# A change to a kernel

A Trainium2 kernel in Tile. Each change is traced through the code before it is run; then its result is given, and at the end why.

## The inputs

From the reference program:

~~~python
D_MODEL = 1024
BATCH = 1
SEQ = 256
DEPTH = 2
N_EVEN = (DEPTH + 1) // 2
N_ODD = DEPTH // 2
GLA_HEADS = 4
GLA_DK = 64
GLA_DV = 128
GLA_GATE_RANK = 16
GLA_GATE_TAU = 16.0
GLA_CHUNK = 64
DSA_HEADS = 4
DSA_HEAD_DIM = 128
IDX_HEADS = 8
IDX_DIM = 64
DSA_TOPK = 256
POOL_WINDOWS = (2, 4, 8, 16)
POOL_GROUPS = 4
POOL_CH = 128
SB_HEADS = 4
SB_HEAD_DIM = 128
BLOCK_Q = 128
ROPE_THETA = 10000.0
NORM_EPS = 1e-6
D_FF = ((8 * D_MODEL + 3 * 256 - 1) // (3 * 256)) * 256
AB_SPLITS = (GLA_HEADS * GLA_DK, GLA_HEADS * GLA_DK, GLA_HEADS * GLA_DV, GLA_GATE_RANK,
             GLA_HEADS * GLA_DV,
             DSA_HEADS * DSA_HEAD_DIM, DSA_HEADS * DSA_HEAD_DIM, DSA_HEADS * DSA_HEAD_DIM,
             IDX_HEADS * IDX_DIM, IDX_DIM, IDX_HEADS)
AB_IN = sum(AB_SPLITS)
D_MIX_AB = GLA_HEADS * GLA_DV + DSA_HEADS * DSA_HEAD_DIM
CD_SPLITS = (POOL_GROUPS * POOL_CH, SB_HEADS * SB_HEAD_DIM, SB_HEADS * SB_HEAD_DIM,
             SB_HEADS * SB_HEAD_DIM)
def setup_inputs(seed=0):
    out = dict(first_inputs(seed))
    for name, value in second_inputs(seed + 1).items():
        if name != "x":
            out[name + "_2"] = value
    return out
def setup_inputs(seed=0):
    import zlib
    import numpy as np
    out = dict(_drawn_inputs(seed))
    spreads = {}
    factors = {'gla_gate_b': 8.0,
     'dsa_q_norm': 5.413,
     'dsa_k_norm': 6.76,
     'sb_q_norm': 5.036,
     'sb_k_norm': 4.875,
     'lambda_q1_2': 6.035,
     'lambda_k1_2': 5.227,
     'lambda_q2_2': 2.91,
     'attn_subln_g_2': 4.968,
     'ffn_norm_g_2': 4.506,
     'final_norm_g_2': 2.716}
    for name, (base, spread) in spreads.items():
        noise = np.random.default_rng([zlib.crc32(name.encode()), seed]).standard_normal(out[name].shape)
        drawn = base * np.exp(spread * noise) if base else spread * noise
        out[name] = __import__('jax').numpy.asarray(drawn.astype(out[name].dtype))
    for name, factor in factors.items():
        out[name] = (out[name] * factor).astype(out[name].dtype)
    return out
~~~

## The kernel

This version passes the check below. Parts that the changes do not touch are left out, as marked.

~~~python
from contextlib import ExitStack, contextmanager
import numpy as np
import concourse.bass as bass
import concourse.tile as tile
from concourse import mybir
from concourse._compat import with_exitstack
F32 = mybir.dt.float32
F32R = mybir.dt.float32r
I32 = mybir.dt.int32
AF = mybir.ActivationFunctionType
ALU = mybir.AluOpType
AX = mybir.AxisListType
PSUM = bass.MemoryType.PSUM
P = 128
D = 1024
KD = 8
S = 256
DFF = 2816
KF = DFF // P
NEXP = 16
CAP = 34
NM = 16
L2 = S + NM
# ... lines 24 to 27 left out
def _constants():
# ... lines 29 to 53 left out
    for which, names in enumerate((("ident", "lt", "ones", "rot", "iota1", "sel4"),
# ... lines 55 to 59 left out
        arrs.append(np.concatenate([np.asarray(parts[n], np.float32) for n in names], axis=1))
# ... lines 61 to 64 left out
    t = np.arange(S)
    band = np.zeros((4, S, S), np.float32)
# ... lines 67 to 80 left out
NROW = 768
def _pack(v):
# ... lines 83 to 97 left out
    rows = [a["gla_out_norm"][0], a["dsa_q_norm"][0], a["dsa_k_norm"][0], a["attn_subln_g_2"][0],
            a["lambda_q1_2"][0], a["lambda_k1_2"][0], a["lambda_q2_2"][0], a["lambda_k2_2"][0]]
    out["rows"] = np.concatenate([x.reshape(-1) for x in rows])
    out["ada0"] = a["ada_w"][0, :, :5120].reshape(KD, P, 5, 2, 512).transpose(2, 3, 1, 0, 4)
# ... lines 102 to 109 left out
    out["gate"] = np.concatenate([a["gla_gate_up"][0], a["gla_gate_b"]], axis=0)
# ... lines 111 to 124 left out
    out["cst"], out["cst1"], out["rope2"], out["band"] = CONST[0], CONST[1], ROPE2, BAND
    return {n: np.ascontiguousarray(x) for n, x in out.items()}
@with_exitstack
def tile_kernel(ctx: ExitStack, tc: tile.TileContext, A: dict, out: bass.AP, dbg=None):
    nc = tc.nc
    dbg = dbg or {}
    def dump(name, ap):
        if name in dbg:
            nc.gpsimd.dma_start(dbg[name], ap)
    def pool(name, bufs=1, **kw):
        return tc.tile_pool(name=name, bufs=bufs, reuse_waits="tile", **kw)
    con = ctx.enter_context(tc.tile_pool(name="con", bufs=1))
    small = ctx.enter_context(tc.tile_pool(name="small", bufs=4))
    xT = con.tile([P, KD, L2], F32, name="xT")
# ... lines 139 to 144 left out
    csts = [cst0, None]
    def C(n):
        which, o, w = COFF[n]
        return csts[which][:, o:o + w]
# ... lines 149 to 155 left out
    def rstd_of(ss, n, width, gain=None, parts=P):
        m = small.tile([P, 8], F32, name="rs_m")
        nc.vector.tensor_scalar(m[:parts, :n], ss, 1.0 / width, EPS, op0=ALU.mult, op1=ALU.add)
# ... lines 159 to 164 left out
    def squares(ps, sqp, ntok, col=0, first=True, tag="nt", bufs=5, atag="sqa", abufs=1):
        c0 = NM if ntok == 2 else 0
        acc = sqp.tile([P, L2 - c0], F32, name="sqa", tag=atag, bufs=abufs)
        sqs = [acc]
        def mm(t, start, stop):
            for i, (t0, n) in enumerate(TOK[:ntok]):
                nc.tensor.matmul(ps[:n, col + i:col + i + 1], t[:, t0 - c0:t0 - c0 + n], C("ones")[:, 0:1],
                                 start=start and i == 0, stop=stop, skip_group_check=True)
        def f(d):
            if d:
                sqs.append(sqp.tile([P, L2 - c0], F32, name="sq", tag=tag, bufs=bufs))
            nc.scalar.activation(sqs[d], xT[:, d, c0:], AF.Square)
            if 2 <= d < KD - 1:
                nc.vector.tensor_tensor(acc, acc, sqs[d - 1], ALU.add)
            if d == KD - 1:
                mm(acc, first, False)
                mm(sqs[d - 1], False, False)
                mm(sqs[d], False, True)
        return f
    def rstd_tok(ps, ntok, col=0):
        m = small.tile([P, 8], F32, name="rs_m")
        r = small.tile([P, 8], F32, name="rs_rt", bufs=2)
        if ntok == 3:
            nc.vector.memset(m[:, 2:3], 1.0)
            nc.vector.tensor_scalar(m[:NM, 2:3], ps[:NM, col + 2:col + 3], 1.0 / D, EPS, op0=ALU.mult, op1=ALU.add)
        nc.vector.tensor_scalar(m[:, :2], ps[:, col:col + 2], 1.0 / D, EPS, op0=ALU.mult, op1=ALU.add)
        nc.gpsimd.tensor_tensor(r[:, :ntok], m[:, :ntok], mhalf[:, :ntok], ALU.pow)
        return r
    def rstd_rows(r, R, ntok, pin=False):
        for i, (t0, n) in enumerate(TOK[:ntok]):
            m = nc.tensor.matmul(R[:, t0:t0 + n], r[:n, i:i + 1].to_broadcast([n, P]), ident[:n, :n], start=True,
                                 stop=True)
            if pin and i == 0:
                tc.keep_in_program_order(m)
    @contextmanager
    def behind(instrs):
        with ExitStack() as g:
            for ins in instrs or ():
                g.enter_context(tc.issue_after(ins))
            yield
    class Weights:
        def __init__(self, plan, load, wsp, ahead=2, depth=3):
            self.plan, self.load, self.wsp, self.ahead, self.depth = list(plan), load, wsp, ahead, depth
            self.raws, self.cur, self.q = [], [], []
            self.n, self.pend, self.bg, self.gate, self.hold, self.last = 0, [], [], None, False, None
        def fill(self):
            while self.plan and len(self.raws) < self.depth - 1:
                src, width = self.plan.pop(0)
                raw = self.load(src)
                self.raws.append([raw[:, o:o + width] for o in range(0, raw.shape[1], width)])
        def more(self):
            if not self.cur:
                self.fill()
                if not self.raws:
                    return False
                self.cur = self.raws.pop(0)
                self.fill()
            raw = self.cur.pop(0)
            n = raw.shape[1]
            hi = self.wsp.tile([P, 1024], F32R, name="whi")
            lo = self.wsp.tile([P, 1024], F32R, name="wlo")
            with behind(self.gate):
                a = nc.scalar.copy(hi[:, :n], raw)
                b = nc.vector.tensor_tensor(lo[:, :n], raw, hi[:, :n].bitcast(F32), ALU.subtract)
            self.gate, self.last = None, (a.ins, b.ins)
            self.q.append((hi[:, :n], lo[:, :n]))
            return True
        def later(self, fn, d=1):
            self.pend.append((self.n + d, fn))
# ... lines 234 to 248 left out
        def next(self):
            while len(self.q) < self.ahead + 1 and self.more():
# ... lines 251 to 253 left out
    def mm3(ps, xh, xl, wh, wl, first, last, **kw):
        nc.tensor.matmul(ps, xh, wh, start=first, stop=False, **kw)
        nc.tensor.matmul(ps, xh, wl, start=False, stop=False, **kw)
        nc.tensor.matmul(ps, xl, wh, start=False, stop=last, **kw)
    def mm3w(ps, xh, xl, wh, wl, first, last, **kw):
        nc.tensor.matmul(ps, wh, xh, start=first, stop=False, **kw)
        nc.tensor.matmul(ps, wh, xl, start=False, stop=False, **kw)
        nc.tensor.matmul(ps, wl, xh, start=False, stop=last, **kw)
    def run_block1():
        with ExitStack() as b1:
            adap = b1.enter_context(pool("adap", 2))
            hp = b1.enter_context(pool("hp", 1))
            rawp = b1.enter_context(pool("rawp", 5))
            b1p = b1.enter_context(pool("b1p", 1))
            psm = b1.enter_context(pool("psm", 4, space=PSUM))
            pst = b1.enter_context(pool("pst", 2, space=PSUM))
            psa = b1.enter_context(pool("psa", 2, space=PSUM))
            csts[1] = b1p.tile([P, CONST[1].shape[1]], F32, name="cst1")
            def load_raw(src):
                t = rawp.tile([P, 2048], F32, name="raw")
                v = t[:, :src.shape[1] * src.shape[2]]
                nc.sync.dma_start(v.rearrange("p (a b) -> p a b", a=src.shape[1]), src)
                return v
            TS = [slice(tt * P, (tt + 1) * P) for tt in range(2)]
            XC = slice(NM, L2)
            posi = b1p.tile([P, 2], I32, name="posi")
            rows = b1p.tile([P, NROW], F32, name="rows")
            gup = b1p.tile([17, S], F32, name="gup")
# ... lines 282 to 291 stand in the diff
            def halves(src):
                return [(src[:, k:k + 4], 1024) for k in (0, 4)]
            def pairs(src, n):
                return [(src[:, k:k + 2], 1024) for k in range(0, n, 2)]
            plan = [(A["abs"][:, k:k + 4], 688) for k in (0, 4)] + halves(A["abw"][0]) + [(A["abk"], 1024)]
            for i in range(1, 6):
                plan += halves(A["abw"][i])
            plan += pairs(A["abo"], KD)
            def ffn_plan(layer):
                return [c for j in range(DFF // 256) for c in halves(A["w1"][layer, j])] + pairs(A["w2"][layer], KF)
            plan += ffn_plan(0)
            for i in range(4):
                plan += halves(A["cdw"][i])
            plan += pairs(A["cdo"], KD) + ffn_plan(1) + [(A["win2"][0][:, :4], 1024)]
            W = Weights(plan, load_raw, wsp, depth=5)
            later = W.later
            def linear(hh, hl, width, evac):
                ps = [psm.tile([P, 512], F32, name="mm") for _ in range(2)]
                nk = 4 if width == 256 else 2
                for pc in range(KD // nk):
                    wh, wl = W.next()
                    for tt in range(2):
                        for q in range(nk):
                            k = pc * nk + q
                            sl = slice(q * width, (q + 1) * width)
                            mm3(ps[tt][:, :width], hh[:, k, TS[tt]], hl[:, k, TS[tt]], wh[:, sl], wl[:, sl],
# ... lines 318 to 320 left out
            def linear_out(act, nk, g, ntok):
                ps = [psm.tile([P, 2, S], F32, name="mm") for _ in range(4)]
# ... lines 323 to 328 left out
                for k in range(nk - 2):
                    W.hold = k >= nk - 8
                    it = [(k, *W.next())]
                    for d in range(KD):
                        run(it, d)
                it = [(k, *W.next()) for k in range(nk - 2, nk)]
                st = psa.tile([P, 512], F32, name="ps_st", tag="sa")
                sq = squares(st, b1p, ntok)
                for d in range(KD):
                    run(it, d)
                    nc.vector.scalar_tensor_tensor(xT[:, d, XC], ps[d // 2][:, d % 2], g[:, d:d + 1], xT[:, d, XC],
                                                   op0=ALU.mult, op1=ALU.add)
                    sq(d)
                return st
            csil = b1p.tile([P, KD], F32, name="csil")
            nc.scalar.activation(csil, V("c"), AF.Silu)
            crep = b1p.tile([P, KD, 32], F32, name="crep")
            nc.vector.tensor_copy(crep, csil[:, :, None].to_broadcast([P, KD, 32]))
            mod = {}
            def ada_cols(layer, part, pc):
                t = mod[layer, part] = b1p.tile([P, KD], F32, name=f"mod{layer}{part}")
                bias = V(f"ab{layer}")[:, part * 8:part * 8 + 8]
                nc.vector.tensor_tensor(t, pc, bias, ALU.add)
                if part in (1, 4):
                    w = V(f"{'mn' if part == 1 else 'fn'}{layer}")
                    nc.vector.scalar_tensor_tensor(t, t, 1.0, w, op0=ALU.add, op1=ALU.mult)
            def ada_half(pc, half, raws):
# ... lines 356 to 360 left out
                sa = b1p.tile([P, 512], F32, name="ada_sb", tag="ada_acc")
                nc.scalar.copy(sa, pa)
                for q in range(4):
                    nc.tensor.matmul(pc[:, half * 4 + q:half * 4 + q + 1], sa[:, q * P:(q + 1) * P],
                                     C("sel4"), start=True, stop=True)
            def ada_first(part, raws, between=None):
                pc = psa.tile([P, 512], F32, name="ps_ac", tag="sa")
                for half in range(2):
                    ada_half(pc, half, raws[half * 2:half * 2 + 2])
                    if half == 0 and between is not None:
                        between()
                ada_cols(0, part, pc[:, :8])
            def ada_pe(part):
                raws = []
                def load(half):
                    for k in (0, 4):
                        t = adap.tile([P, 2048], F32, name="raw_a")
                        nc.sync.dma_start(t.rearrange("p (a b) -> p a b", a=4), A["ada0"][part, half][:, k:k + 4])
                        raws.append(t)
                box = []
                def step(half):
                    if half == 0:
                        box.append(b1p.tile([P, KD], F32, name="ada_sums"))
                    pc = pst.tile([P, 512], F32, name="tr")
                    ada_half(pc, 0, raws[half * 2:half * 2 + 2])
                    nc.vector.tensor_copy(box[0][:, half * 4:half * 4 + 4], pc[:, :4])
                    if half == 0:
# ... lines 388 to 394 left out
            def ada_load():
                if ada_src:
                    l, p_, c = ada_src.pop(0)
                    t = adap.tile([P, 2048], F32, name="raw_a")
                    nc.sync.dma_start(t.rearrange("p (a b) -> p a b", a=2), A["ada"][l, p_, c])
                    ada_raw.append(t)
            def ada_step(layer, part, k, box):
                def f():
                    if k == 0:
                        box.append(b1p.tile([P, D], F32, name="ada_acc"))
# ... lines 405 to 408 left out
                    else:
                        nc.vector.scalar_tensor_tensor(acc, w, csil[:, k:k + 1], acc, op0=ALU.mult, op1=ALU.add)
# ... lines 411 to 422 left out
            W.bg += [None] * 7
            for p_ in (2, 3, 4):
                W.bg += ada_pe(p_)
            W.bg += [ada_load, ada_load]
            for l_, p_ in ada_parts:
                box = []
                for k in range(KD):
                    W.bg += [ada_step(l_, p_, k, box)] + [None] * (k in (1, 4, 7))
                W.bg.append(ada_sum(l_, p_, box))
            def need(layer, part):
                while (layer, part) not in mod:
                    W.background()
                return mod[layer, part]
            def norm_apply(R, layer, which, pre=None):
                a, b = need(layer, 1 if which == 0 else 4), need(layer, 0 if which == 0 else 3)
                hh = hp.tile([P, KD, S], F32R, name="hT_hi")
                hl = hp.tile([P, KD, S], F32R, name="hT_lo")
                for k in range(KD):
                    t = b1p.tile([P, S], F32, name="nt", bufs=5)
                    nc.vector.scalar_tensor_tensor(t, xT[:, k, XC], a[:, k:k + 1], R[:, XC], op0=ALU.mult, op1=ALU.mult)
                    i1 = nc.scalar.activation(hh[:, k], t, AF.Identity, bias=b[:, k:k + 1])
                    i2 = nc.vector.scalar_tensor_tensor(hl[:, k], t, b[:, k:k + 1], hh[:, k].bitcast(F32), op0=ALU.add,
                                                        op1=ALU.subtract)
                    if k == 1:
                        W.gate, W.hold = (i1.ins, i2.ins), False
                return hh, hl
            def norm_rows(st):
                r = rstd_tok(st, 2)
                R = psa.tile([P, 512], F32, name="ps_R", tag="sa")
                rstd_rows(r, R, 2)
                return R
            def half_mix(p, tags):
                return [p.tile([P, 4, S], F32R, name=f"mix_{t}", tag=t) for t in tags]
            def to_mixT(m, tt, src):
# ... lines 457 to 463 left out
                nc.vector.tensor_tensor(ml[:, :, TS[tt]], tr3, dst.bitcast(F32), ALU.subtract)
            def ffn(layer, st, ntok):
                R = norm_rows(st)
                hh, hl = norm_apply(R, layer, 1)
                with ExitStack() as fx:
                    gp = fx.enter_context(pool("gp", 1))
                    gh = gp.tile([P, KF, S], F32R, name="gT_hi")
                    gl = gp.tile([P, KF, S], F32R, name="gT_lo")
                    for j in range(DFF // 256):
                        ps = [psm.tile([P, 512], F32, name="mm") for _ in range(2)]
                        for pc in range(4):
                            wh, wl = W.next()
                            for ft in range(2):
                                for q in range(2):
                                    k = pc * 2 + q
                                    for u in range(2):
                                        sl = slice(q * 512 + u * 256 + ft * P, q * 512 + u * 256 + (ft + 1) * P)
                                        mm3w(ps[ft][:, u * 256:(u + 1) * 256], hh[:, k], hl[:, k], wh[:, sl], wl[:, sl],
                                             k == 0 and u == 0, k == KD - 1, skip_group_check=True)
                        for ft in range(2):
                            f = 2 * j + ft
                            sg = gp.tile([P, 256], F32, name="sg", bufs=2)
                            nc.scalar.activation(sg, ps[ft][:, :256], AF.Silu)
                            nc.vector.tensor_tensor(sg, ps[ft][:, 256:], sg, ALU.mult)
                            nc.scalar.copy(gh[:, f], sg)
                            nc.vector.tensor_tensor(gl[:, f], sg, gh[:, f].bitcast(F32), ALU.subtract)
                    return linear_out(lambda k: (gh[:, k], gl[:, k]), KF, need(layer, 5), ntok)
            def head_rstd(ps):
                ss = small.tile([P, 4], F32, name="hss")
                jk = b1p.tile([P, P], F32, name="junk")
                for h in range(4):
                    nc.scalar.activation(jk, ps[:, h * P:(h + 1) * P], AF.Square, accum_out=ss[:, h:h + 1])
                return rstd_of(ss, 4, 128)
# ... lines 497 to 502 stand in the diff
                for tt in range(2):
                    nc.vector.tensor_scalar(ang[:, tt], C("invf"), posf[:, tt:tt + 1], None, op0=ALU.mult)
                kk = mp.tile([P, 2, 64], F32, name="kk")
                nc.vector.tensor_scalar(kk, ang, 0.15915494309189535, 12582912.0, op0=ALU.mult, op1=ALU.add)
                nc.vector.tensor_scalar(kk, kk, -12582912.0, None, op0=ALU.add)
                c1, c2 = 6.28125, 0.0019350051879882812
                c3 = 6.283185307179586 - c1 - c2
                for cc in (c1, c2, c3):
                    nc.vector.scalar_tensor_tensor(ang, kk, -cc, ang, op0=ALU.mult, op1=ALU.add)
                nc.vector.tensor_scalar(ang, ang, 3.1415925, -3.1415925, op0=ALU.min, op1=ALU.max)
                sin = mp.tile([P, 2, 64], F32, name="sin")
                cos = mp.tile([P, 2, 64], F32, name="cos")
                nc.scalar.activation(sin, ang, AF.Sin)
                nc.scalar.activation(cos, ang, AF.Sin, scale=0.5)
                nc.vector.tensor_tensor(cos, cos, cos, ALU.mult)
                nc.vector.tensor_scalar(cos, cos, -2.0, 1.0, op0=ALU.mult, op1=ALU.add)
                tabs = {}
                ci = mp.tile([P, 2, 32], F32, name="ci")
                si = mp.tile([P, 2, 2, 32], F32, name="si")
                bias = mp.tile([P, P], F32, name="cbias")
                def tables():
                    for n in ("dq", "dk"):
                        w = row(n)
                        tcs = mp.tile([P, 2, 2, 64], F32, name=f"tc_{n}")
                        tsn = mp.tile([P, 2, 2, 64], F32, name=f"ts_{n}")
                        for h in range(2):
                            wh = w[:, None, h * 64:(h + 1) * 64].to_broadcast([P, 2, 64])
                            nc.vector.tensor_tensor(tcs[:, :, h], cos, wh, ALU.mult)
                            nc.vector.tensor_tensor(tsn[:, :, 1 - h], sin, wh, ALU.mult)
                        nc.vector.tensor_scalar(tsn[:, :, 0], tsn[:, :, 0], -1.0, None, op0=ALU.mult)
                        tabs[n] = (tcs, tsn)
                ev = cos.rearrange("p t (i two) -> p t i two", two=2)[:, :, :, 0]
                es = sin.rearrange("p t (i two) -> p t i two", two=2)[:, :, :, 0]
                nc.vector.tensor_copy(ci, ev)
# ... lines 537 to 568 stand in the diff
                gq = mp.tile([P, 2, S], F32, name="gq", tag="at")
                nc.gpsimd.memset(glT, 1.0)
                def ev_small(tt, ps):
                    nc.vector.tensor_scalar(iw[:, tt], ps[:, 64:72], (8 ** -0.5) * (64 ** -0.5), None, op0=ALU.mult)
                    gl_ = tp.tile([P, 16], F32, name="gl_")
                    nc.vector.tensor_copy(gl_, ps[:, 72:88])
                    nc.scalar.mul(gq[:, tt], ps[:, 88:344], 0.125)
                    ik2 = tp.tile([P, 2, 2, 32], F32, name="ik2")
                    m2 = tp.tile([P, 2, 32], F32, name="ikm")
                    pv = ps[:, :64].rearrange("p (h i) -> p h i", h=2)
                    nc.vector.tensor_tensor(ik2[:, 0], pv, ci[:, tt, None, :].to_broadcast([P, 2, 32]), ALU.mult)
                    for h in range(2):
                        nc.vector.tensor_tensor(m2[:, h], pv[:, 1 - h], si[:, tt, h], ALU.mult)
                    nc.vector.tensor_tensor(ik2[:, 0], ik2[:, 0], m2, ALU.add)
                    nc.vector.tensor_copy(ik2[:, 1], ik2[:, 0])
                    def t():
# ... lines 585 to 601 left out
                iqT = mp.tile([P, 4, S], F32, name="iqT")
# ... lines 603 to 605 left out
                ga = mp.tile([P, 2, S], F32, name="ga")
                dec = mp.tile([P, 2, 4], F32, name="dec")
                ee = mp.tile([P, 2, 2, S], F32, name="ee")
                ee2 = mp.tile([P, 2, 2, S], F32, name="ee2")
                e1, e2, e3, e4 = ee[:, 0], ee[:, 1], ee2[:, 0], ee2[:, 1]
                def decay1():
                    pz = psa.tile([P, 512], F32, name="ps_z", tag="sa")
                    for tt in range(2):
                        nc.tensor.matmul(pz[:, tt * 256:(tt + 1) * 256], glT[:17, TS[tt]], gup, start=True, stop=True)
                    ab_ = t5("ab_")
                    nc.scalar.activation(ab_, pz, AF.Abs)
                    nc.scalar.activation(ab_, ab_, AF.Exp, scale=-1.0)
                    nc.scalar.activation(ab_, ab_, AF.Ln, bias=1.0)
                    nc.vector.scalar_tensor_tensor(ga.rearrange("p a b -> p (a b)"), pz, 0.0, ab_, op0=ALU.min,
                                                   op1=ALU.subtract)
                    later(lambda: decay2(0), 2)
                def decay2(tt):
                    pb = psa.tile([P, 512], F32, name="ps_b", tag="sa")
                    nc.tensor.matmul(pb[:, :256], C("gb"), ga[:, tt], start=True, stop=True)
                    nc.tensor.matmul(pb[:, 256:], C("gm"), ga[:, tt], start=True, stop=True)
                    pl = psa.tile([P, 512], F32, name="ps_l", tag="sa")
# ... lines 627 to 632 left out
                    nc.scalar.activation(e2[:, tt], pb[:, 256:], AF.Exp, scale=-1.0)
# ... lines 634 to 638 left out
                linear(hh, hl, 344, ev_small)
                later(tables)
                vg = mp.tile([P, 2, 512], F32, name="vg")
                linear(hh, hl, 512, lambda tt, ps: nc.scalar.copy(vg[:, tt], ps))
                qkaT = mp.tile([P, 2, 2, S], F32, name="qkaT")
                qaT, kaT = qkaT[:, 0], qkaT[:, 1]
                qkd = mp.tile([P, 2, 2, S], F32, name="qkd")
# ... lines 646 to 668 left out
                def gla_state(cn=0):
                    tt, b0 = cn // 2, (cn % 2) * 64
                    pk = psa.tile([P, 512], F32, name="ps_kv", tag="sa")
# ... lines 672 to 676 left out
                    for s2 in range(2):
# ... lines 678 to 681 left out
                        for pr_ in range(2):
                            nc.vector.scalar_tensor_tensor(gst[cn + 1][hs, pr_, s2], gst[cn][hs, pr_, s2],
                                                           dec[hs, pr_, cn:cn + 1], pk[hs, pr_ * P:(pr_ + 1) * P],
                                                           op0=ALU.mult, op1=ALU.add)
# ... lines 686 to 690 left out
                def gla_at(tt):
# ... lines 692 to 694 left out
                    for s2 in range(2):
                        hs = slice(s2 * 64, (s2 + 1) * 64)
                        pa = psa.tile([P, 512], F32, name="ps_at", tag="sa")
# ... lines 698 to 700 left out
                        nc.vector.copy_predicated(at4[:, :, s2], C("gb").bitcast(I32)[:, None, :].to_broadcast([P, 2, P]),
# ... lines 702 to 705 left out
                def gla_out(tt, at):
                    po = psa.tile([P, 512], F32, name="ps_og", tag="sa")
# ... lines 708 to 729 left out
                linear(hh, hl, 256, ev_gqk)
                def ev_iq(tt, ps):
# ... lines 732 to 735 left out
                    nc.vector.tensor_tensor(m1, v, ci[:, tt, None, None, :].to_broadcast([P, 8, 2, 32]), ALU.mult)
                    for h in range(2):
                        nc.vector.tensor_tensor(m2[:, :, h], v[:, :, 1 - h],
                                                si[:, tt, h, None, :].to_broadcast([P, 8, 32]), ALU.mult)
                    nc.vector.tensor_tensor(m1_, m1_, m2_, ALU.add)
                    transpose_to(iqT[:, :, TS[tt]], m1_, then=(lambda: later(lambda: indexer(0))) if tt else None)
                def ev_qk(n, dst):
                    def f(tt, ps):
# ... lines 744 to 756 left out
                        nc.vector.tensor_tensor(m1, v, tcs[:, tt, None].to_broadcast([P, 4, 2, 64]), ALU.mult)
                        for h in range(2):
                            nc.vector.tensor_tensor(m2[:, :, h], v[:, :, 1 - h],
                                                    tsn[:, tt, None, h].to_broadcast([P, 4, 64]), ALU.mult)
                        nc.vector.tensor_tensor(m1_, m1_, m2_, ALU.add)
                        last = n == "dk" and tt == 1
                        transpose_to(dst[:, :, TS[tt]], m1_, then=(lambda: later(lambda: dsa(0))) if last else None)
                    return f
                scs = [mp.tile([P, (tt + 1) * P], F32, name=f"sc{tt}") for tt in range(2)]
                def indexer(step):
# ... lines 767 to 770 left out
                    pr = [psa.tile([P, 512], F32, name="ps_rel", tag="sa") for _ in range(2)]
# ... lines 772 to 774 left out
                    for s2 in range(2):
                        h = hp_ * 2 + s2
                        rl = tp.tile([P, S], F32, name="rl")
# ... lines 778 to 780 left out
                        else:
                            nc.vector.scalar_tensor_tensor(sc, rl[:, :n], iw[:, tt, h:h + 1], sc,
                                                           op0=ALU.mult, op1=ALU.add)
                    if step < 7:
                        later(lambda: indexer(step + 1))
                    if hp_ == 3:
                        nc.vector.tensor_tensor(sc[:, tt * P:n], sc[:, tt * P:n], bias, ALU.add)
                        later(lambda: top(tt, 0))
                def top(tt, rnd):
# ... lines 790 to 799 left out
                    nc.vector.tensor_tensor(sc[:, tt * P:n], sc[:, tt * P:n], bias, ALU.min)
# ... lines 801 to 803 left out
                def dsa(u):
# ... lines 805 to 808 left out
                    lg = tp.tile([P, S], F32, name="lg")
                    nc.vector.scalar_tensor_tensor(lg[:, :n], pl[:, :n], rq[:, tt, h:h + 1], scs[tt],
                                                   op0=ALU.mult, op1=ALU.add)
                    nc.vector.tensor_reduce(mx_[:, u:u + 1], lg[:, :n], axis=AX.X, op=ALU.max, negate=True)
                    nc.scalar.activation(lg[:, :n], lg[:, :n], AF.Exp, bias=mx_[:, u:u + 1],
# ... lines 814 to 826 left out
                def dsa_pv(tt):
                    po = psa.tile([P, 512], F32, name="ps_o", tag="sa")
# ... lines 829 to 835 left out
                    nc.vector.tensor_tensor(od.rearrange("p (h d) -> p h d", h=4),
                                            po.rearrange("p (h d) -> p h d", h=4),
                                            rc[:, :, None].to_broadcast([P, 4, P]), ALU.mult)
                    dump(f"odsa{tt}", od)
                    later(lambda: to_mixT(m_dsa, tt, od))
                linear(hh, hl, 512, ev_iq)
                qT = mp.tile([P, 4, S], F32, name="qT", tag="ee")
                linear(hh, hl, 512, ev_qk("dq", qT))
                kT = mp.tile([P, 4, S], F32, name="kT", tag="gst")
                linear(hh, hl, 512, ev_qk("dk", kT))
# ... lines 846 to 851 left out
                linear(hh, hl, 512, ev_gr)
                vd = mp.tile([P, 2, 512], F32, name="vd", tag="qkaT")
                linear(hh, hl, 512, lambda tt, ps: nc.scalar.copy(vd[:, tt], ps))
                m_dsa = half_mix(hp, ("hT_hi", "hT_lo"))
                W.flush()
# ... lines 857 to 859 left out
            def cd_mixer(mx, st):
                R = norm_rows(st)
                hh, hl = norm_apply(R, 1, 0)
                dump("h1", hh.bitcast(F32))
                mp = mx.enter_context(pool("mp1", 1))
                tp = mx.enter_context(pool("tp1", 2))
                qT = mp.tile([P, 4, S], F32, name="qT1")
                kT = mp.tile([P, 4, S], F32, name="kT1")
                band = mp.tile([P, 4, 384], F32, name="band")
                pw = mp.tile([P, 4, P], F32, name="poolw")
                nc.gpsimd.dma_start(band.rearrange("p a b -> p (a b)"), A["band"])
                nc.gpsimd.dma_start(pw, A["poolw"])
# ... lines 872 to 895 left out
                ltb = C("lt")[:, None, :].to_broadcast([P, 4, P])
# ... lines 897 to 899 left out
                def stick_z(h0):
                    for h in (h0, h0 + 1):
                        pz = psa.tile([P, 512], F32, name="ps_z1", tag="sa")
# ... lines 903 to 905 left out
                    later(lambda: stick_z(2) if h0 == 0 else stick_l())
                def stick_l():
                    nc.scalar.activation(l, z, AF.Abs)
                    nc.scalar.activation(l, l, AF.Exp, scale=-1.0)
                    nc.scalar.activation(l, l, AF.Ln, bias=1.0)
                    later(stick_sp)
                def stick_sp():
                    nc.vector.scalar_tensor_tensor(sp, z, 0.0, l, op0=ALU.max, op1=ALU.add)
                    diag(sp, nc.vector)
                    later(lambda: stick_f(0), 2)
                def stick_f(h0):
                    if h0 == 0:
                        nc.vector.scalar_tensor_tensor(z, z, 0.0, l, op0=ALU.min, op1=ALU.subtract)
                    for h in (h0, h0 + 1):
                        pf = psa.tile([P, 512], F32, name="ps_f1", tag="sa")
# ... lines 921 to 923 left out
                        nc.vector.tensor_tensor(z[:, h], z[:, h], pf[:, :384], ALU.subtract)
                    nc.scalar.activation(l[:, h0:h0 + 2], z[:, h0:h0 + 2], AF.Exp)
                    if h0 == 0:
# ... lines 927 to 931 left out
                linear(hh, hl, 512, ev(qT, V("sbq"), 128 ** -0.5))
                linear(hh, hl, 512, ev(kT, V("sbk"), None))
                m_pool = half_mix(mp, ("mp_hi", "mp_lo"))
                def pool_g(g):
# ... lines 936 to 941 left out
                    def f():
# ... lines 943 to 947 left out
                        nc.vector.tensor_tensor(m_pool[1][:, g], yy, m_pool[0][:, g].bitcast(F32), ALU.subtract)
# ... lines 949 to 955 left out
                linear(hh, hl, 512, ev_u)
                linear(hh, hl, 512, lambda tt, ps: nc.scalar.copy(vs[:, tt], ps))
                m_sb = half_mix(hp, ("hT_hi", "hT_lo"))
                W.flush()
                for tt in range(2):
                    po = psa.tile([P, 512], F32, name="ps_o1", tag="sa")
# ... lines 962 to 968 left out
                    dump(f"osb{tt}", ob)
                    later(lambda tt=tt, ob=ob: to_mixT(m_sb, tt, ob))
                return lambda k: [t[:, k % 4] for t in (m_pool if k < 4 else m_sb)]
            with ExitStack() as mx:
                mix = ab_mixer(mx)
                st = linear_out(mix, KD, need(0, 2), 2)
            dump("xm0", xT[:, :, XC])
            st = ffn(0, st, 2)
            dump("xf0", xT[:, :, XC])
            nc.sync.dma_start(wr, A["router"])
            nc.sync.dma_start(rope, A["rope2"])
            lm = row("lam").rearrange("p (a b c) -> p a b c", a=2, b=2)
            lv = b1p.tile([P, 2, 64], F32, name="lv")
            ls = b1p.tile([P, 2], F32, name="ls")
            nc.vector.tensor_tensor(lv, lm[:, :, 0], lm[:, :, 1], ALU.mult)
            nc.vector.tensor_reduce(ls, lv, axis=AX.X, op=ALU.add)
            tc.keep_in_program_order(nc.scalar.activation(ls, ls, AF.Exp))
            nc.scalar.copy(subln, row("subln"))
            nc.vector.tensor_tensor(nlam, ls[:, 1:2], ls[:, 0:1], ALU.subtract)
            nc.vector.tensor_scalar(nlam, nlam, -LAM_INIT, None, op0=ALU.add)
            with ExitStack() as mx:
                mix = cd_mixer(mx, st)
                st = linear_out(mix, KD, need(1, 2), 2)
            dump("xm1", xT[:, :, XC])
            st = ffn(1, st, 3)
            dump("xf1", xT[:, :, XC])
            return rstd_tok(st, 3), W.q
# ... lines 996 to 998 left out
    with ExitStack() as late:
        rawp = late.enter_context(pool("rawp2", NSLOT))
        rawx = late.enter_context(pool("rawx", 1))
        psm = late.enter_context(pool("psm2", 4, space=PSUM))
        pst = late.enter_context(pool("pst2", 1, space=PSUM))
        pso = late.enter_context(pool("pso2", 1, space=PSUM))
        psa = late.enter_context(pool("psa2", 2, space=PSUM))
        def load_raw(src, p=rawp, tag="raw2"):
            t = p.tile([P, 4096], F32, name="raw2", tag=tag)
            if len(src.shape) == 4:
                v = t.rearrange("p (a b c) -> p a b c", a=src.shape[1], b=src.shape[2])
            else:
                t = t[:, :src.shape[1] * src.shape[2]]
                v = t.rearrange("p (a b) -> p a b", a=src.shape[1])
            nc.sync.dma_start(v, src)
            return t
        ps_l = [None]
        def run_mixer2():
            with ExitStack() as b2:
                mp = b2.enter_context(pool("mp2", 1))
                tp = b2.enter_context(pool("tp2", 2))
                W = Weights([(A["win2"][0][:, 4:], 1024)] + [(A["win2"][i], 1024) for i in (1, 2, 3, 5, 4)]
                            + [(A["wout2"][i], 1024) for i in range(2)], load_raw, wsp, ahead=2, depth=NSLOT + 1)
                W.q = list(head)
                later = W.later
                W.fill()
                R = psa.tile([P, 512], F32, name="ps_R", tag="sa")
                rstd_rows(r_x2, R, 3)
                hx = rawx.tile([P, 2, KD, L2], F32R, name="h2T", tag="x0")
                hh, hl = hx[:, 0], hx[:, 1]
                for k in range(KD):
                    t = tp.tile([P, L2], F32, name="ta", bufs=4)
                    nc.vector.scalar_tensor_tensor(t, xT[:, k], V("mn2")[:, k:k + 1], R[:, :L2], op0=ALU.mult,
                                                   op1=ALU.mult)
                    i1 = nc.scalar.copy(hh[:, k], t)
                    i2 = nc.vector.tensor_tensor(hl[:, k], t, hh[:, k].bitcast(F32), ALU.subtract)
                    if k == 1:
                        W.gate = (i1.ins, i2.ins)
                dump("hn2", hh.bitcast(F32))
                def in_proj(evac):
                    ps = [psm.tile([P, 512], F32, name="mm") for _ in range(4)]
                    for pc in range(4):
                        wh, wl = W.next()
                        for b in range(4):
                            for q in range(2):
                                k = pc * 2 + q
                                sl = slice(q * 512 + b * P, q * 512 + (b + 1) * P)
                                mm3w(ps[b][:, :L2], hh[:, k], hl[:, k], wh[:, sl], wl[:, sl], k == 0, k == KD - 1)
# ... lines 1047 to 1055 left out
                def ev_rope(dst, last):
                    def f(b, ps):
                        t = dst[:, b]
                        nc.scalar.copy(t, ps)
                        def g():
                            pr = psa.tile([P, 512], F32, name="ps_rot", tag="sa")
# ... lines 1062 to 1065 left out
                            nc.vector.tensor_tensor(t, t, m, ALU.add)
# ... lines 1067 to 1082 left out
                def att(u):
# ... lines 1084 to 1091 left out
                    for j in range(2):
                        ss = psa.tile([P, 512], F32, name="ps_s2", tag="sa")
# ... lines 1094 to 1099 left out
                        nc.scalar.activation(e[j], ss[:, :L2], AF.Exp, scale=0.125, bias=mx_[:, j:j + 1],
# ... lines 1101 to 1110 left out
                    nc.vector.scalar_tensor_tensor(e[0], e[1], rc_[:, 1:2], e[0], op0=ALU.mult, op1=ALU.add)
# ... lines 1112 to 1136 left out
                def att_n(i, po, t0, n):
# ... lines 1138 to 1154 left out
                    def g():
# ... lines 1156 to 1162 left out
                        nc.vector.tensor_tensor(mal[:, :, t0:t0 + m], tr3, dst.bitcast(F32), ALU.subtract)
# ... lines 1164 to 1176 left out
                def ev_cc(b, ps):
# ... lines 1178 to 1180 left out
                    for j in (1, 2):
                        nc.vector.scalar_tensor_tensor(y, u[:, j:j + L2], cw[:, j, b:b + 1], y, op0=ALU.mult, op1=ALU.add)
                def ev_cb(b, ps):
# ... lines 1184 to 1186 left out
                    nc.vector.tensor_tensor(mcl[:, b], y, mch[:, b].bitcast(F32), ALU.subtract)
                in_proj(ev_cc)
                in_proj(ev_cb)
                W.flush()
# ... lines 1191 to 1194 left out
                sq = squares(pl, tp, 3, col=3 * NEXP, first=False, tag="ta", bufs=4)
                for d in range(KD):
                    ps = psm.tile([P, 512], F32, name="mm")
                    wh, wl = W.next()
# ... lines 1199 to 1202 left out
                    nc.vector.tensor_tensor(xT[:, d], xT[:, d], ps[:, :L2], ALU.add)
                    def lg(d=d):
                        for i, (t0, n) in enumerate(TOK):
                            nc.tensor.matmul(pl3[:n, i], xT[:, d, t0:t0 + n], wr[:, d], start=d == 0 and i == 0,
                                             stop=d == KD - 1, skip_group_check=True)
                    mms.append(lg)
                    sq(d)
# ... lines 1210 to 1212 left out
                dump("x2", xT)
        nc.vector.tensor_tensor(wr, wr, V("fn2")[:, :, None].to_broadcast([P, KD, NEXP]), ALU.mult)
        run_mixer2()
        wide.close()
        with ExitStack() as b3:
# ... lines 1218 to 1221 left out
            def load_e(src):
                nload[0] += 1
                w = "rrr021rrww"[(nload[0] - 1) % 10]
                if w in "rw":
                    return load_raw(src, rawp if w == "r" else raww)
                return load_raw(src, rawx, "x" + w)
            def p1(n):
                return psa.tile([P, 512], F32, name=n, tag="sa")
            pl = ps_l[0]
            pl3 = pl[:, :3 * NEXP].rearrange("p (a b) -> p a b", a=3)
            r3 = rstd_tok(pl, 3, col=3 * NEXP)[:, :3]
# ... lines 1233 to 1235 left out
            def bc(t, n=3):
                return t[:, :, None].to_broadcast([P, n, NEXP])
# ... lines 1238 to 1240 left out
            nc.vector.tensor_tensor(af[:, :2], pl3[:, :2], bc(mx[:, :2], 2), ALU.subtract)
            nc.vector.tensor_scalar(af[:NM, 2], pl3[:NM, 2], mx[:NM, 2:3], None, op0=ALU.subtract)
            for i in range(3):
                n = TOK[i][1]
                nc.scalar.activation(af[:n, i], af[:n, i], AF.Exp, scale=r3[:n, i:i + 1], accum_out=mx[:n, i:i + 1])
            nc.vector.reciprocal(mx, mx)
            nc.vector.tensor_tensor(af, af, bc(mx), ALU.mult)
            dump("aff", af)
# ... lines 1249 to 1255 left out
            for k0 in (0, 4):
                for i in range(3):
                    t0, n = TOK[i]
                    tr = psm.tile([P, 512], F32, name="mm")
                    for q in range(4):
                        nc.tensor.transpose(tr[:n, q * P:(q + 1) * P], xT[:, k0 + q, t0:t0 + n], ident)
# ... lines 1262 to 1270 left out
            nc.vector.tensor_tensor_scan(cum, wk, wk, 0.0, op0=ALU.add, op1=ALU.bypass)
# ... lines 1272 to 1289 left out
            def gather_half(oh, xg, ne, k0):
# ... lines 1291 to 1297 left out
                nc.vector.tensor_tensor(xg[:, k0:k0 + 4, :w], pg[:, :4 * w].rearrange("p (k c) -> p k c", k=4),
                                        V("fn2")[:, k0:k0 + 4, None].to_broadcast([P, 4, w]), ALU.mult)
            def gather_aff(e0, ne, xg):
                sa = ep.tile([P, 2, 2, CAP], F32, name="sa")
                for i in range(2):
                    for j in range(ne):
                        nc.vector.tensor_scalar(sa[:, i, j], C("iota1"), pos[:, i, e0 + j:e0 + j + 1],
                                                af[:, i, e0 + j:e0 + j + 1], op0=ALU.is_equal, op1=ALU.mult)
                for j in range(ne):
                    gather[e0 + j] = (xg, j * CAP, sa[:, :, j])
# ... lines 1308 to 1315 left out
            for e in range(NEXP):
                xg, c0, sa = gather[e] if e else (xg0, 0, None)
                cs = slice(c0, c0 + CAP)
                pg = [psm.tile([P, 512], F32, name="mm") for b in range(4)]
                for k in range(KD):
                    if e == 0 and k == 1:
                        gather_half(oh0, xg0, 1, 4)
                        gather_aff(0, 1, xg0)
                        sa = gather[0][2]
                    w = load_e(A["egu"][e, k])
# ... lines 1326 to 1330 left out
                sT = ep.tile([P, S], F32, name="sT")
                pt = pst.tile([P, 512], F32, name="tr")
                for tt in range(2):
                    nc.tensor.transpose(pt[:CAP, tt * P:(tt + 1) * P], sa[:, tt], ident)
                nc.scalar.copy(sT[:CAP], pt[:CAP, :S])
                nc.vector.tensor_copy(sT[64:64 + CAP], pt[:CAP, :S])
# ... lines 1337 to 1351 left out
                for j in range(4):
                    wd = load_e(A["edown"][e, j])
# ... lines 1354 to 1362 left out
                for d2 in range(4):
                    b0 = (d2 // 2) * 64
                    pc = psa.tile([P, 2, S], F32, name="ps_c", tag="sa")
# ... lines 1366 to 1368 left out
                    xs = xT[:, d2 * 2:d2 * 2 + 2, NM:]
                    nc.vector.tensor_tensor(xs, xs, pc, ALU.add)
                    if e == NEXP - 1:
                        if d2 == 0:
                            psy = pst.tile([P, 512], F32, name="tr")
                            sq = squares(psy, ep, 2, tag="hb", bufs=2, atag="sT")
                        for d in (d2 * 2, d2 * 2 + 1):
                            sq(d)
            r = rstd_tok(psy, 2)
            R = p1("ps_R")
# ... lines 1379 to 1400 left out
~~~

## The check

Each version is built for the chip and then run in the instruction-level simulator with its race detector on. The run must end, and the outputs must be finite and agree with the reference within bounds. A version can fail by a data race, a semaphore race, a deadlock, NaN or inf, wrong values, a read of memory that it has not written, or a refusal by the build. The simulator fills memory that was never written with NaN and refuses most reads of bytes that still belong to an earlier tile. Tile gives a tile its slot at its first write; tiles of one tag take their slots in the order in which the code first writes them, while other ready work may be reordered; a deadlock over slots is found when the kernel is built.

## Change 1, to the kernel above

~~~diff
--- before.py
+++ after.py
@@ -282,10 +282,9 @@
             nc.sync.dma_start(posi, A["pos"])
             nc.sync.dma_start(vec, A["vec"])
             nc.sync.dma_start(cst0, A["cst"])
-            first = [load_raw(A["ada0"][0, half][:, k:k + 4]) for half in range(2) for k in (0, 4)]
+            first = [load_raw(A["ada0"][1, half][:, k:k + 4]) for half in range(2) for k in (0, 4)]
             nc.sync.dma_start(xT, A["x"])
-            nc.sync.dma_start(csts[1], A["cst1"])
-            first.append(load_raw(A["ada0"][1, 0][:, :4]))
+            first.append(load_raw(A["ada0"][0, 0][:, :4]))
             def row(n):
                 o, w = ROWS[n]
                 return rows[:, o:o + w]
@@ -497,6 +496,36 @@
             def ab_mixer(mx):
                 mp = mx.enter_context(pool("mp", 1))
                 tp = mx.enter_context(pool("tp", 2))
+                st = psa.tile([P, 512], F32, name="ps_st", tag="sa")
+                ada_first(1, first[:4])
+                sq = squares(st, b1p, 2)
+                for d in range(KD):
+                    sq(d)
+                first.extend(load_raw(A["ada0"][0, half][:, k:k + 4]) for half, k in ((0, 4), (1, 0), (1, 4)))
+                W.more()
+                nc.sync.dma_start(csts[1], A["cst1"])
+                W.more()
+                split = W.last
+                nc.sync.dma_start(rows, A["rows"].rearrange("(a n) -> a n", a=1).to_broadcast([P, NROW]))
+                nc.sync.dma_start(gup, A["gate"])
+                r = rstd_tok(st, 2)
+                R = psm.tile([P, 512], F32, name="mm")
+                xs = adap.tile([P, 2048], F32, name="raw_a").rearrange("p (k t) -> p k t", k=KD)
+                def norm_first():
+                    rstd_rows(r, R, 2, pin=True)
+                    for k in range(KD):
+                        nc.vector.scalar_tensor_tensor(xs[:, k], xT[:, k, XC], mod[0, 1][:, k:k + 1], R[:, XC],
+                                                       op0=ALU.mult, op1=ALU.mult)
+                ada_first(0, first[4:], norm_first)
+                b = mod[0, 0]
+                hh = hp.tile([P, KD, S], F32R, name="hT_hi")
+                hl = hp.tile([P, KD, S], F32R, name="hT_lo")
+                for k in range(KD):
+                    with behind(split):
+                        nc.scalar.activation(hh[:, k], xs[:, k], AF.Identity, bias=b[:, k:k + 1])
+                        nc.vector.scalar_tensor_tensor(hl[:, k], xs[:, k], b[:, k:k + 1], hh[:, k].bitcast(F32),
+                                                       op0=ALU.add, op1=ALU.subtract)
+                dump("h0", hh.bitcast(F32))
                 posf = mp.tile([P, 2], F32, name="posf")
                 nc.vector.tensor_copy(posf, posi)
                 ang = mp.tile([P, 2, 64], F32, name="ang")
@@ -537,32 +566,6 @@
                 nc.vector.tensor_scalar(si[:, :, 0], es, -1.0, None, op0=ALU.mult)
                 nc.vector.tensor_copy(si[:, :, 1], es)
                 nc.vector.tensor_scalar(bias, C("ge"), -1.0, -NEG, op0=ALU.add, op1=ALU.mult)
-                st = psa.tile([P, 512], F32, name="ps_st", tag="sa")
-                ada_first(0, first[:4])
-                sq = squares(st, b1p, 2)
-                for d in range(KD):
-                    sq(d)
-                first.extend(load_raw(A["ada0"][1, half][:, k:k + 4]) for half, k in ((0, 4), (1, 0), (1, 4)))
-                nc.sync.dma_start(rows, A["rows"].rearrange("(a n) -> a n", a=1).to_broadcast([P, NROW]))
-                nc.sync.dma_start(gup, A["gate"])
-                W.more()
-                W.more()
-                r = rstd_tok(st, 2)
-                R = psm.tile([P, 512], F32, name="mm")
-                def norm_first():
-                    rstd_rows(r, R, 2, pin=True)
-                ada_first(1, first[4:], norm_first)
-                a, b = mod[0, 1], mod[0, 0]
-                xs = adap.tile([P, 2048], F32, name="raw_a").rearrange("p (k t) -> p k t", k=KD)
-                for k in range(KD):
-                    nc.vector.tensor_tensor(xs[:, k], xT[:, k, XC], R[:, XC], ALU.mult)
-                hh = hp.tile([P, KD, S], F32R, name="hT_hi")
-                hl = hp.tile([P, KD, S], F32R, name="hT_lo")
-                for k in range(KD):
-                    nc.scalar.activation(hh[:, k], xs[:, k], AF.Identity, scale=a[:, k:k + 1], bias=b[:, k:k + 1])
-                    nc.vector.tensor_scalar(xs[:, k], xs[:, k], a[:, k:k + 1], b[:, k:k + 1], op0=ALU.mult, op1=ALU.add)
-                    nc.vector.tensor_tensor(hl[:, k], xs[:, k], hh[:, k].bitcast(F32), ALU.subtract)
-                dump("h0", hh.bitcast(F32))
                 ikT = mp.tile([P, S], F32, name="ikT")
                 iw = mp.tile([P, 2, 8], F32, name="iw")
                 glT = mp.tile([32, S], F32, name="glT")
~~~

### Trace

1. Hunks in order.
- Hunk 1: the four first `raw` tiles now hold `A["ada0"][1, half]` instead of part 0. The fifth holds `A["ada0"][0, 0][:, :4]`. The DMA into `csts[1]` leaves this place. Touched: `rawp` tag `raw` (5 slots), the b1p tile `cst1`.
- Hunk 2: the opening block of `ab_mixer` moves above the rotary tables. Part 1 is computed first, part 0 second. `csts[1]`, `rows` and `gup` are loaded among or after the two `W.more()` calls. `xs` is written inside `norm_first` with the gain folded in. `hh`/`hl` come from `xs` and `b` under `behind(split)`.
- Hunk 3: the old block goes, with its `a`, its in-place rewrite of `xs`, and its `scale=a` activation.

2. Do the indices of `ada0` still match the parts? The pack is `reshape(KD, P, 5, 2, 512).transpose(2, 3, 1, 0, 4)`, so the axes are part, half, partition, k, column. `first[:4]` = part 1 (half 0, k 0), (0,4), (1,0), (1,4), and goes to `ada_first(1, first[:4])`. `first[4]` = part 0 (0,0), and the extension gives (0,4), (1,0), (1,4), so `first[4:]` is part 0 in the order `raws[half * 2:half * 2 + 2]` expects. `ada_cols(0, 1, ...)` takes the bias at columns 8 to 15, adds 1 and multiplies by `mn0`; `ada_cols(0, 0, ...)` only adds the bias. Data and names agree.

3. Slots of `raw`, five in all. Loads 1 to 5 are `first[0..4]`. Loads 6, 7, 8 (`first[5..7]`) take slots released by `first[0..2]`, whose reads stand in `ada_first(1, ...)`, emitted before the `extend`. The first `W.more()` calls `fill` with depth 5: four loads, 9 to 12, then `raws.pop(0)` and another `fill`, load 13. Load 9 takes the slot of `first[3]`. Loads 10 to 13 need slots released by `first[4..7]` and load 9; `first[4..7]` are read in `ada_first(0, first[4:], ...)`, emitted later. The first plan entry is `(A["abs"][:, k:k + 4], 688)`, 4 × 344 = 1376 columns, so two pieces of 688; both `W.more()` calls use load 9 only. The second call finds `self.cur` nonempty and issues no load.

4. Can loads 10 to 13 on the sync queue hold back something that `ada_first(0, ...)` needs? After them in code order stand `csts[1]`, `rows` and `gup`, which formerly stood before them. The worst case is that all three wait behind load 13. The visible needs of `ada_first(0)` include `first[4..7]` (loads 5 to 8, ahead of 9), `C("sel4")`, and for `norm_first` `ident`, `xT`, `r` and `mod[0, 1]`. The line `(("ident", "lt", "ones", "rot", "iota1", "sel4"),` puts `sel4` and `ones` in constant block 0, and `cst0` is loaded at the start. Nothing printed on that path reads `cst1`, `rows` or `gup`. The matmuls of `ada_half` are left out, lines 356 to 360; their body itself is unchanged. So loads 10 to 13 are released and the three DMAs follow. No cycle shows.

5. Is there a read of `cst1` before its write? Of the constants, the block between hunk 1 and the new DMA reads columns of `vec` (`V("c")`, `V("ab0")`, `V("mn0")`) and, from the constant blocks, `C("sel4")` and `C("ones")`. The first printed reads of the second block are `C("invf")` for `ang` and `C("ge")` for `bias`, now both after `nc.sync.dma_start(csts[1], A["cst1"])`. `C("gb")` and `C("gm")` come with `decay2`, later still. `rows` is read by `tables` through `row("dq")`, queued by `later(tables)` after `linear(hh, hl, 344, ev_small)`. `gup` is read in `decay1`, defined below. Every printed reader follows its writer.

6. What does `norm_first` read and write? It is called when `half == 0`, after `ada_half(pc, 0, ...)`. At that time `mod[0, 1]` exists: `ada_first(1, ...)` ended with `ada_cols`. `mod[0, 0]` does not yet exist, and it is only taken as `b` after `ada_first(0)` returns. The vector instruction takes `xT[:, k, XC]` from SBUF, a [P, 1] scalar from SBUF and `R[:, XC]` from PSUM: one PSUM tensor input, within what the Trainium skill's PSUM page allows VectorE. `R` has L2 = 272 columns, written by `rstd_rows(r, R, 2)` over `TOK[:2]`; `c0 = NM` in `squares` for two token tiles shows these cover columns 16 to 271, which is `XC`. Trip k = 0 writes `xs[:, 0]`, k = 3 `xs[:, 3]`, k = 7 columns 1792 to 2047 of the 2048. Full and inside.

7. `xs` in `adap` (two slots, tag `raw_a`): its first write is now earlier, inside `ada_first(0)`. Other `raw_a` writers, `ada_pe` and `ada_load`, run from `W.bg`; `W.more()` does not call the background. So `xs` is still the first tile of the tag, and its last read is the `hl` instruction at k = 7. Its slot comes free without any later instruction being needed.

8. PSUM slots. In `psa` (two), `pc` of part 1 is first written by the `sel4` matmuls, `st` by `mm(acc, ...)` at d = 7, then `pc` of part 0 takes the slot freed by `ada_cols(0, 1, ...)`. `st` is freed by `rstd_tok`. Inside `norm_first` the matmuls into `R` use a `psm` tile, so no third `sa` tile is open. `R` is now released by the eight vector reads in the middle of `ada_first(0)`, which need `mod[0, 1]`, already finished without `R`. These vector reads wait on the pinned matmul, and that matmul waits on `r`, from `st`; none waits on half 1 of part 0.

9. Arithmetic. Before: hi = round(a·xs + b), lo = a·xs + b − hi. Now xs = (xT·a)·R, hi = Identity(xs + b), lo = (xs + b) − hi. ScalarE computes `func(scale * in + bias)` by the Trainium skill's ScalarE page, so with the default scale the sum is right. Moving `a` into the product changes only fp32 rounding. `hh` is written as F32R and read as `bitcast(F32)`, so the low part absorbs the rounding.

10. Does `behind(split)` close a loop? `self.last = (a.ins, b.ins)` is set by the second `W.more()`: one scalar copy and one vector subtract. Each `hh` activation follows that copy on ScalarE, each `hl` follows that subtract on VectorE. Both split instructions need load 9 and the `whi`/`wlo` slots; load 9 needs `first[3]` read, in part 1. Neither needs `hh`, `xs` or `mod[0, 0]`. The edges point from later code to earlier code. They carry no data ordering, but hi/lo data order comes from the tracked read of `hh[:, k]`.

11. The pinned matmul in `norm_first` keeps its place between the two halves. If the pin covered TensorE alone, what precedes it is part 1, the statistics and half 0 of part 0, all independent of it. The Trainium skill does not say how the pin works across queues; loads 10 to 13 preceded it in the former order too, so what is newly in front of it is `csts[1]`, plus `rows` and `gup` after the loads. None of those is an input of the matmul.

12. Names: `a` is gone; the printed `ab_mixer` lines use no `a` afterwards. `hh`, `hl`, `st`, `r`, `R` remain defined, and `linear(hh, hl, 344, ev_small)` reads them. Pool sizes do not change: the same tiles of the same shapes are taken.

13. Weighing. The reordering keeps parts and chunks paired, and all constants are written before printed readers. The riskiest new access is `mod[0, 1][:, k:k + 1]` inside `norm_first` together with the late `cst1`; `ada_first(1, first[:4])` and the DMA before `C("invf")` close them. What remains is the sync-queue order around loads 10 to 13, where no dependency back was found. The forecast is that the version passes.

Verdict before the run: it passes the check (chance of passing: 88 in 100).

### Result

The version passed the check.

## Why change 1 passed

A near version read memory that it had not written, or went out of bounds:

~~~text
RuntimeError: Attempt to read data for sbuf tensor cst1_94 (id: 14) accessed memory that's uninitialized
~~~

From that version to this one:

~~~diff
--- before.py
+++ after.py
@@ -497,4 +497,34 @@
                 mp = mx.enter_context(pool("mp", 1))
                 tp = mx.enter_context(pool("tp", 2))
+                st = psa.tile([P, 512], F32, name="ps_st", tag="sa")
+                ada_first(1, first[:4])
+                sq = squares(st, b1p, 2)
+                for d in range(KD):
+                    sq(d)
+                first.extend(load_raw(A["ada0"][0, half][:, k:k + 4]) for half, k in ((0, 4), (1, 0), (1, 4)))
+                W.more()
+                nc.sync.dma_start(csts[1], A["cst1"])
+                W.more()
+                split = W.last
+                nc.sync.dma_start(rows, A["rows"].rearrange("(a n) -> a n", a=1).to_broadcast([P, NROW]))
+                nc.sync.dma_start(gup, A["gate"])
+                r = rstd_tok(st, 2)
+                R = psm.tile([P, 512], F32, name="mm")
+                xs = adap.tile([P, 2048], F32, name="raw_a").rearrange("p (k t) -> p k t", k=KD)
+                def norm_first():
+                    rstd_rows(r, R, 2, pin=True)
+                    for k in range(KD):
+                        nc.vector.scalar_tensor_tensor(xs[:, k], xT[:, k, XC], mod[0, 1][:, k:k + 1], R[:, XC],
+                                                       op0=ALU.mult, op1=ALU.mult)
+                ada_first(0, first[4:], norm_first)
+                b = mod[0, 0]
+                hh = hp.tile([P, KD, S], F32R, name="hT_hi")
+                hl = hp.tile([P, KD, S], F32R, name="hT_lo")
+                for k in range(KD):
+                    with behind(split):
+                        nc.scalar.activation(hh[:, k], xs[:, k], AF.Identity, bias=b[:, k:k + 1])
+                        nc.vector.scalar_tensor_tensor(hl[:, k], xs[:, k], b[:, k:k + 1], hh[:, k].bitcast(F32),
+                                                       op0=ALU.add, op1=ALU.subtract)
+                dump("h0", hh.bitcast(F32))
                 posf = mp.tile([P, 2], F32, name="posf")
                 nc.vector.tensor_copy(posf, posi)
@@ -537,34 +567,4 @@
                 nc.vector.tensor_copy(si[:, :, 1], es)
                 nc.vector.tensor_scalar(bias, C("ge"), -1.0, -NEG, op0=ALU.add, op1=ALU.mult)
-                st = psa.tile([P, 512], F32, name="ps_st", tag="sa")
-                ada_first(1, first[:4])
-                sq = squares(st, b1p, 2)
-                for d in range(KD):
-                    sq(d)
-                first.extend(load_raw(A["ada0"][0, half][:, k:k + 4]) for half, k in ((0, 4), (1, 0), (1, 4)))
-                W.more()
-                nc.sync.dma_start(csts[1], A["cst1"])
-                W.more()
-                split = W.last
-                nc.sync.dma_start(rows, A["rows"].rearrange("(a n) -> a n", a=1).to_broadcast([P, NROW]))
-                nc.sync.dma_start(gup, A["gate"])
-                r = rstd_tok(st, 2)
-                R = psm.tile([P, 512], F32, name="mm")
-                xs = adap.tile([P, 2048], F32, name="raw_a").rearrange("p (k t) -> p k t", k=KD)
-                def norm_first():
-                    rstd_rows(r, R, 2, pin=True)
-                    for k in range(KD):
-                        nc.vector.scalar_tensor_tensor(xs[:, k], xT[:, k, XC], mod[0, 1][:, k:k + 1], R[:, XC],
-                                                       op0=ALU.mult, op1=ALU.mult)
-                ada_first(0, first[4:], norm_first)
-                b = mod[0, 0]
-                hh = hp.tile([P, KD, S], F32R, name="hT_hi")
-                hl = hp.tile([P, KD, S], F32R, name="hT_lo")
-                for k in range(KD):
-                    with behind(split):
-                        nc.scalar.activation(hh[:, k], xs[:, k], AF.Identity, bias=b[:, k:k + 1])
-                        nc.vector.scalar_tensor_tensor(hl[:, k], xs[:, k], b[:, k:k + 1], hh[:, k].bitcast(F32),
-                                                       op0=ALU.add, op1=ALU.subtract)
-                dump("h0", hh.bitcast(F32))
                 ikT = mp.tile([P, S], F32, name="ikT")
                 iw = mp.tile([P, 2, 8], F32, name="iw")
~~~

The place most easily broken is the order between the write of `cst1` and its first reads. Tile tracks dependencies in the order in which the code is traced, so a read traced before any write has nothing to wait on. The change drops `nc.sync.dma_start(csts[1], A["cst1"])` from its place before `ab_mixer` and puts it between the two `W.more()` calls.

In the near version that block still stood below the rotary tables. `nc.vector.tensor_scalar(ang[:, tt], C("invf"), ...)` and `nc.vector.tensor_scalar(bias, C("ge"), ...)` were then traced before the DMA. Its message names `cst1_94` as read while uninitialized. It does not name the reading instruction; likely it is the `ang` one, the first printed read of a constant outside the printed names of block 0.

The passing version moves the whole block above `posf`, so the DMA is traced before both reads and they wait for it. The earlier reads in the block, `C("ones")` and `C("sel4")`, belong to block 0, loaded by `nc.sync.dma_start(cst0, A["cst"])`. In the kernel before the change, the load ahead of `ab_mixer` protected the same reads. The deciding rule comes from the code and the message: a tile's write must be traced before its reader.

On a chip. No chip run of this version is shown, and a pass in the simulator leaves that open.

The trace in hindsight. The forecast was right. Step 5 decided it: it lists `C("invf")` and `C("ge")` after the `cst1` DMA, and the near version's message confirms that this was the live risk. Step 11 is false in "loads 10 to 13 preceded it in the former order too, so what is newly in front of it is `csts[1]`, plus `rows` and `gup` after the loads": all three DMAs stood before `norm_first` in the old code as well; only their order against the loads changed. The conclusion survives. Step 6 is false in "`R` has L2 = 272 columns": `R` is `psm.tile([P, 512], F32, name="mm")`, 512 columns wide, of which the read takes `XC`, columns 16 to 271. Its conclusion about that range survives. Steps 4 and 5 lean on the unprinted body of `ada_half` and on unprinted names of block 1; step 11 leaves the pin's reach open. The pass settles, for the simulator, the doubts about the sync queue, the pin and the `behind(split)` edges.

To carry over. When the load of a constant tile is moved later in a Tile kernel, find every accessor of that tile, including reads hidden behind a helper such as `C(n)`, and check that each is traced after the new place of the load.
